# A change to a kernel

A Trainium2 kernel in raw Bass. Each change is traced through the code before it is run; then its result is given, and at the end why.

## The inputs

From the reference program:

~~~python
D_MODEL = 1024
BATCH = 1
SEQ = 256
DEPTH = 2
D_FF = 2816
EPS = 1e-6
NSA_HEADS = 8
NSA_KV_GROUPS = 2
HEAD_DIM = 64
NSA_WIDTH = NSA_HEADS * HEAD_DIM
KV_WIDTH = NSA_KV_GROUPS * HEAD_DIM
CMP_BLOCK = 32
CMP_STRIDE = 16
CMP_HIDDEN = 128
SLC_BLOCK = 64
RATIO = SLC_BLOCK // CMP_STRIDE
SLC_TOP_N = 16
WINDOW = 512
Q_BLOCK = 128
FORCE_BONUS = 1e4
CONV_WIDTH = 512
CONV_K = 3
IN_SIZES = (NSA_WIDTH, 3 * NSA_HEADS, KV_WIDTH, KV_WIDTH, KV_WIDTH, KV_WIDTH,
            KV_WIDTH, KV_WIDTH, CONV_WIDTH, CONV_WIDTH, CONV_WIDTH)
IN_COLS = sum(IN_SIZES)
IN_SPLITS = tuple(int(s) for s in np.cumsum(IN_SIZES)[:-1])
MIX_OUT = NSA_WIDTH + CONV_WIDTH
RWKV_HEAD = 64
RWKV_HEADS = D_MODEL // RWKV_HEAD
DECAY_LORA = 64
AAA_LORA = 64
GATE_LORA = 128
LNX_EPS = 64e-5
DEPTH_2 = 1
MEM_LEN = 256
SSD_HEADS = 16
SSD_HEAD_DIM = 64
SSD_INNER = SSD_HEADS * SSD_HEAD_DIM
SSD_GROUPS = 4
SSD_STATE = 128
SSD_CONV = 4
SSD_CHUNK = 128
ATT_HEADS = 16
ATT_HEAD_DIM = 64
KV_RANK = 256
def setup_inputs(seed=0):
    out = dict(first_inputs(seed))
    for name, value in second_inputs(seed + 1).items():
        if name != "x":
            out[name + "_2"] = value
    for name, value in third_inputs(seed + 2).items():
        if name != "x":
            out[name + "_3"] = value
    return out
def setup_inputs(seed=0):
    import zlib
    import numpy as np
    out = dict(_drawn_inputs(seed))
    spreads = {}
    factors = {'gla_b_gate_3': 3.42, 'gla_norm_3': 35.028, 'kv_norm_3': 23.006, 'swa_sinks_3': 64.0}
    for name, (base, spread) in spreads.items():
        noise = np.random.default_rng([zlib.crc32(name.encode()), seed]).standard_normal(out[name].shape)
        drawn = base * np.exp(spread * noise) if base else spread * noise
        out[name] = __import__('jax').numpy.asarray(drawn.astype(out[name].dtype))
    for name, factor in factors.items():
        out[name] = (out[name] * factor).astype(out[name].dtype)
    return out
~~~

## The kernel

This version passes the check below. Parts that the changes do not touch are left out, as marked.

~~~python
import itertools
from contextlib import ExitStack
import numpy as np
import concourse.bass as bass
from concourse import mybir
P = 128
D = 1024
FF = 2816
NF = FF // P
T1 = 256
T3 = 272
W3 = 320
# ... lines 13 to 28 left out
    at, out = 0, {}
# ... lines 30 to 33 left out
COLS, NCOL = table(
# ... lines 35 to 46 left out
def constants():
    c = np.zeros((P, NCST), np.float32)
    def put(name, a):
        at, n = CSTS[name]
# ... lines 51 to 67 left out
    low = [((ih // (2 * b) == jh // (2 * b)) & (ih % (2 * b) >= b) & (jh % (2 * b) < b)).astype(np.float32)
# ... lines 69 to 82 left out
    at = np.concatenate([np.arange(16, T3), np.arange(16)]).astype(np.float32)
    ang = at[None, :] * freq[:, None].astype(np.float32)
    cos, sin, turn = np.ones((P, T3), np.float32), np.zeros((P, T3), np.float32), np.zeros((P, P), np.float32)
# ... lines 86 to 97 left out
def bc(ap, *shape):
    full = list(ap.shape) + list(shape)
    for _ in shape:
        ap = ap.unsqueeze(len(ap.shape))
    return ap.broadcast_to(full)
# ... lines 103 to 110 left out
class Line:
    def __init__(self, e, own):
        self.e, self.own, self.n, self.top = e, own, 0, {}
    def wait_ge(self, h, v):
        if self.top.get(id(h), 0) < v:
            self.top[id(h)] = v
            self.e.wait_ge(h, v)
    def mark(self, inst):
        inst.then_inc(self.own, 1)
        self.n += 1
    def turn(self):
        self.wait_ge(self.own, self.n)
    def tt(self, o, a, b, op):
        return self.e.tensor_tensor(o, a, b, op)
    def ts(self, o, a, s1, s2, op0, op1=None):
        if s2 is None:
            return self.e.tensor_scalar(o, a, s1, None, op0)
        return self.e.tensor_scalar(o, a, s1, s2, op0, op1)
    def stt(self, o, a, s, b, op0, op1):
        return self.e.scalar_tensor_tensor(o, a, s, b, op0, op1)
    def cp(self, o, a):
        return self.e.tensor_copy(o, a)
# ... lines 133 to 136 left out
    def act(self, o, a, f, **kw):
        return self.e.activation(o, a, f, **kw)
    def mm(self, o, a, b, first=True, final=True, loose=False):
        return self.e.matmul(o, a, b, start=first, stop=final, skip_group_check=loose)
    def mm3(self, o, a, b, first=True, final=True, loose=False):
# ... lines 142 to 144 left out
    def tr(self, o, a, ident):
        return self.e.transpose(o, a, ident)
def p3(ap, k):
    return ap.rearrange("p (k t) -> p k t", k=k)
class Weights:
    def __init__(self, K):
        self.K, self.units = K, []
        K.at += (WPHASE - K.at) % ROW
        self.raw, at = K.place("raw", NRAW * UNIT)
# ... lines 154 to 158 left out
        self.his, self.before, self.last = [], [], {}
    def add(self, *aps, spare=None, at=()):
        first, at = len(self.units), list(at)
# ... lines 162 to 176 left out
    def col(self, w, k):
        return [x[:, k * P:(k + 1) * P] for x in self.views(w)]
# ... lines 179 to 184 left out
    def hi(self, act, upto):
        for w in range(self.at_act, min(upto, len(self.units))):
            act.wait_ge(self.landed[w % NRAW], 16 * (w // NRAW + 1))
            if self.before[w] is not None:
                act.wait_ge(*self.used(self.before[w]))
            r = w % NRAW * UNIT
            act.act(self.views(w)[0], self.raw[:, r:r + UNIT], ACT.Copy).then_inc(self.cvh, 1)
            self.at_act = w + 1
    def low(self, e, w):
        e.wait_ge(self.cvh, w + 1)
        r = w % NRAW * UNIT
        hi, lo = self.views(w)
        return e.tt(lo, self.raw[:, r:r + UNIT], hi.bitcast(F32), ALU.subtract)
    def lo(self, dve, upto):
        for w in range(self.at_dve, min(upto, len(self.units))):
            if w % 3 != 2:
                self.low(dve, w).then_inc(self.cvl, 1)
            self.at_dve = w + 1
    def lo_pool(self, pool, upto):
        for w in range(self.at_pool, min(upto, len(self.units))):
            if w % 3 == 2:
                self.low(pool, w).then_inc(self.cvp, 1)
            self.at_pool = w + 1
# ... lines 208 to 212 left out
    def used(self, w):
        return self.done, w + 1
class K:
    def __init__(self, nc, ctx, d, out):
# ... lines 217 to 219 left out
        self.at = (nc.sbuf_base + 63) // 64 * 64
        self.W = Weights(self)
        self.par, self.parat = self.place("par", NPAR * SLOT)
        self.cst, self.cols, self.rows = [self.place(n, w)[0] for n, w in
                                          (("cst", NCST), ("cols", NCOL + P), ("rows", NROW))]
        self.xT = p3(self.place("xT", 8 * T3)[0][:, :], 8)
        h, at = self.place("hT_hi", 8 * T3)
        l, lat = self.place("hT_lo", 8 * T3)
        self.Hf, self.Lf = p3(h[:, :], 8), p3(l[:, :], 8)
        self.X = {T1: [self.even("h" + n, a, 8, T1) for n, a in (("h", at), ("l", lat))],
                  T3: [self.even("w" + n, a, 8, W3) for n, a in (("h", at), ("l", self.parat + 4 * P))],
                  "kv": [p3(self.alias("k" + n, a, 8 * T3)[:, :], 8) for n, a in (("h", at), ("l", lat))]}
        self.yT = p3(self.place("yT", 8 * T3)[0][:, :], 8)
        self.sq_, at = self.place("sq", 8 * T3)
        self.sq, self.sqR = p3(self.sq_[:, :], 8), {
            T1: self.even("sqr", at, 8, T1), T3: p3(self.alias("sqr3", at, 8 * T3)[:, :], 8)}
        self.rstd = p3(self.place("rstd", 3 * T3)[0][:, :], 3)
        self.tmp = p3(self.place("tmp", 4 * T3)[0][:, :], 4)
        self.small, _ = self.place("small", 464)
        self.NA = (nc.sbuf_usable_end - self.at) // 4 // 16 * 16
        self.A, self.Aat = self.place("arena", self.NA)
        self.banks = ctx.enter_context(nc.psum_tensor("ps", [P, 8, 512], F32))
        self.ps = [self.banks[:, i, :] for i in range(8)]
        self.ident, self.ones = self.c("ident"), self.c("ones")
# ... lines 244 to 247 left out
        at = self.at
        self.at += (4 * n + 63) // 64 * 64
        return self.nc.alloc_sbuf_tensor_at(name, [P, n], dt, offset=at), at
    def alias(self, name, at, n, dt=F32R):
# ... lines 252 to 261 left out
        def buf(n, *shape):
            v = self.A[:, pos[0]:pos[0] + n]
            pos[0] += n
            assert pos[0] <= self.NA, (pos[0], self.NA)
            if shape:
                names = "abcd"[:len(shape)]
                v = v.rearrange("p (%s) -> p %s" % (" ".join(names), " ".join(names)), **dict(zip(names, shape)))
            return v
# ... lines 270 to 285 left out
    def c(self, name, j=None, w=128):
        at, n = CSTS[name]
        if j is None:
            return self.cst[:, at:at + n]
        return self.cst[:, at + j * w:at + (j + 1) * w]
    def col(self, name, j):
        at = COLS[name][0] + j
        return self.cols[:, at:at + 1]
    def row(self, name):
        at, n = ROWS[name]
# ... lines 296 to 298 left out
class Enter:
    def __init__(self, K):
        self.K = K
# ... lines 302 to 305 left out
        K, W = self.K, self.K.W
# ... lines 307 to 315 left out
    def gains(self):
# ... lines 317 to 323 left out
        K, late = self.K, self.asked
# ... lines 325 to 329 left out
    def have(self, e):
        e.wait_ge(self.c2, 32)
# ... lines 332 to 341 left out
        self.K, self.prev, self.ol = K, prev, K.sem("out")
    def pe(self, pe):
        pass
    def act(self, act):
        for k in range(8):
            self.prev.upd_act(act, k)
# ... lines 348 to 357 left out
class Norm:
    def __init__(self, K, T, mult, add, bank, sq=None):
        self.K, self.T, self.mult, self.add, self.bank = K, T, mult, add, bank
        self.sq = K.sq if sq is None else sq
        self.sum, self.var, self.rs, self.spr = [K.sig(n, 1) for n in ("nsum", "nvar", "nrs", "nspr")]
# ... lines 363 to 365 left out
    def sums(self, pe, parts, first=True, final=True):
        K, ps = self.K, self.K.ps[self.bank]
# ... lines 368 to 376 left out
        ps = self.K.ps[self.bank]
# ... lines 378 to 389 left out
    def power(self, pool):
        half = self.K.c("half")
# ... lines 392 to 395 left out
    def spread(self, pe):
        K = self.K
        pe.wait_ge(*self.rs(0))
        for m, c, n in tiles(self.T):
            t = pe.mm(self.out[:, c:c + n], self.r[0:n, m:m + 1].broadcast_to([n, P]), K.ident[0:n, 0:n])
        t.then_inc(self.spr.h, 1)
# ... lines 402 to 404 left out
    def __init__(self, K, T, down, gain, j, half, over=None, sq=None):
        self.K, self.T, self.down, self.over = K, T, down, over
        self.sq = K.sq if sq is None else sq
        self.gain = lambda k: K.col(gain, j * 8 + k)
        f = 4.0 if half else 1.0
        self.norm = Norm(K, T, f / D, f * 1e-6, self.BANK, self.sq)
        self.y, self.ya, self.ysq, self.pr, self.xu = [
            K.sig(*a) for a in (("y", 6), ("ycopy", 2), ("ysq", 8), ("pair", 1), ("xu", 8))]
    def pe(self, pe):
        K, more = self.K, self.T == T3
        pe.wait_ge(*self.y(0))
        self.norm.sums(pe, [(0, self.pr(0)), (7, self.ysq(7))])
        K.hold(pe, 3, 6 if more else 4)
        self.norm.spread(pe)
        K.hold(pe, 3, 5)
    def act(self, act):
        K, T = self.K, self.T
        for n in range(8):
            act.wait_ge(*self.down.bank(n))
            act.act(self.sq[:, n, 0:T], self.down.ps(n)[:, 0:T], ACT.Square).then_inc(self.ysq.h, 1)
            if n in self.COPIED:
                act.act(K.yT[:, n, 0:T], self.down.ps(n)[:, 0:T], ACT.Copy).then_inc(self.ya.h, 1)
            if n in (1, 4):
                self.K.W.hi(act, self.down.upto(4 + n // 4))
    def added(self, dve, k, j):
        T = self.T
        return dve.tt(self.sq[:, k, 0:T], self.sq[:, k, 0:T], self.sq[:, j, 0:T], ALU.add)
    def dve(self, dve):
        K, T = self.K, self.T
# ... lines 434 to 460 left out
        K, T = self.K, self.T
# ... lines 462 to 472 left out
        self.K, self.T, self.down, self.n = K, T, down, n
        self.f = 2.0 if half else 1.0
        self.norm = Norm(K, T, 1.0 / D, self.f * self.f * 1e-5, 6)
        self.y, self.mn, self.yc, self.ysq, self.pr = [
            K.sig(*a) for a in (("y", 8), ("mean", 1), ("yc", 8), ("ysq", 8), ("pair", 3))]
# ... lines 478 to 480 left out
        K, T = self.K, self.T
# ... lines 482 to 489 left out
        K = self.K
        self.means(pe)
        K.hold(pe, 3, 7)
        for part, first, final, n in ((0, True, False, 2), (1, False, False, 2), (2, False, False, 1), (3, False, False, 0),
                                      (4, False, True, 4)):
# ... lines 495 to 498 left out
    def act(self, act):
        K, T = self.K, self.T
        K.W.hi(act, self.down.upto(5))
        for k in range(8):
            act.wait_ge(*self.yc(k))
            act.act(K.sq[:, k, 0:T], K.yT[:, k, 0:T], ACT.Square).then_inc(self.ysq.h, 1)
    def dve(self, dve):
        K, T = self.K, self.T
# ... lines 507 to 528 left out
        K, T = self.K, self.T
# ... lines 530 to 533 left out
        K, T = self.K, self.T
# ... lines 535 to 539 left out
class Lazy:
    def __init__(self, K, T, prev, gain, j, kept=True, led=False, bank=4):
        self.K, self.T, self.prev, self.led = K, T, prev, led
        self.X = K.X["kv" if led else T]
        self.lead = None
        self.gain = lambda k: K.col(gain, j * 8 + k)
        self.hh, self.hl, self.sq, self.pr = [K.sig(*a) for a in (("hh", 8), ("hl", 8), ("sq", 8), ("pair", 1))]
        if kept:
            self.rs = K.sig("rstd", 1)
        self.norm = Norm(K, T, 1.0 / D, 1e-6, bank)
        self.start = isinstance(prev, Enter)
        self.var, self.after = K.small[:, 0:3], 4e-6
    def act(self, act):
        K, T = self.K, self.T
# ... lines 554 to 574 left out
        K, T = self.K, self.T
# ... lines 576 to 589 left out
    def low(self, dve, k):
        K, T = self.K, self.T
        dve.stt(self.X[1][:, k, 0:T], K.xT[:, k, 0:T], self.gain(k), self.X[0][:, k, 0:T].bitcast(F32),
                ALU.mult, ALU.subtract).then_inc(self.hl.h, 1)
    def variance(self, dve):
        K, T = self.K, self.T
# ... lines 596 to 604 left out
        self.norm.variance(dve, then=(self.var, self.after))
    def pool(self, pool):
        self.prev.upd_pool(pool)
    def scale(self, act):
        act.wait_ge(*self.norm.spr(0))
        act.act(self.K.rstd[:, 2, 0:self.norm.T], self.norm.out, ACT.Copy).then_inc(self.rs.h, 1)
    def root(self, pool):
        self.norm.power(pool)
class Again(Lazy):
    def __init__(self, K, T, lead, gain, j):
        self.K, self.T, self.prev, self.lead = K, T, lead, lead
        self.X = K.X[T]
        self.gain = lambda k: K.col(gain, j * 8 + k)
        self.hh, self.hl, self.rs = [K.sig(*a) for a in (("hh", 8), ("hl", 8), ("rstd", 1))]
        self.norm, self.start = lead.entry.norm, False
    def act(self, act):
        for k in range(8):
            act.wait_ge(*self.lead.done(max(k, 1)))
            self.high(act, k)
        self.lead.empty(act)
# ... lines 625 to 631 left out
    def root(self, pool):
        self.lead.turned(pool, self.rs)
# ... lines 634 to 636 left out
        self.K, self.T, self.prev = K, T, prev
        self.hh, self.hl = K.sig("hh", 8), K.sig("hl", 8)
    def act(self, act):
        K, T = self.K, self.T
        self.prev.upd_act(act, 0)
        for k in range(8):
            if k < 7:
                self.prev.upd_act(act, k + 1)
            act.wait_ge(*self.prev.x(k))
            act.act(K.X[T][0][:, k, 0:T], K.xT[:, k, 0:T], ACT.Copy).then_inc(self.hh.h, 1)
    def dve(self, dve):
        K, T = self.K, self.T
# ... lines 649 to 660 left out
    def __init__(self, K, T, prev, gain, j=0, parts=True):
        self.K, self.T, self.prev, self.parts = K, T, prev, parts
        self.gain = lambda k: K.col(gain, j * 8 + k)
        self.sq, self.wh = K.sig("sq", 8), K.sig("whole", 8)
        if parts:
            self.hh, self.hl = K.sig("hh", 8), K.sig("hl", 8)
        self.norm = Norm(K, T, 1.0 / D, 1e-6, 4)
    def pe(self, pe):
        for k in range(8):
            self.norm.sums(pe, [(k, self.sq(k))], k == 0, k == 7)
            self.K.hold(pe, 3, 4 if k == 7 else 2 if self.T == T1 else 1)
        self.norm.spread(pe)
        self.K.hold(pe, 3, 4)
    def act(self, act):
        K, T = self.K, self.T
        for k in range(8):
            self.prev.upd_act(act, k)
            act.wait_ge(*self.prev.x(k))
            act.act(K.sq[:, k, 0:T], K.xT[:, k, 0:T], ACT.Square).then_inc(self.sq.h, 1)
        for k in range(8 * self.parts):
            act.wait_ge(*self.wh(k))
            act.act(K.X[T][0][:, k, 0:T], K.sq[:, k, 0:T], ACT.Copy).then_inc(self.hh.h, 1)
    def dve(self, dve):
        K, T = self.K, self.T
# ... lines 685 to 700 left out
class Down:
    BANKS = (6, 7, 0, 1, 2, 3, 4, 5)
    def __init__(self, K, T, name, src, nk, ready, free=None, spare=()):
        self.K, self.T, self.src, self.nk, self.ready, self.free = K, T, src, nk, ready, free
        self.u = K.W.add(*[K.d[name][j] for j in range(nk)], spare=spare, at=range(nk - len(spare), nk))
        self.after = self.u + nk
# ... lines 707 to 713 left out
    def bank(self, n):
        return self.fin(n) if n < 7 else self.K.W.used(self.u + self.nk - 1)
    def pe(self, pe):
        K, T, nk = self.K, self.T, self.nk
# ... lines 718 to 732 left out
    def act(self, act):
        for k in range(self.nk - 3):
            self.K.W.hi(act, min(self.u + k + self.ahead, self.upto(3)))
# ... lines 736 to 879 left out
class Evacs:
    def __init__(self, K, who):
        self.who = who
        self.by = {"A": K.sig("eva", who.count("A")), "D": K.sig("evd", who.count("D"))}
    def __call__(self, i):
        return self.by[self.who[i]](self.who[:i].count(self.who[i]))
    def h(self, i):
        return self.by[self.who[i]].h
class Param:
# ... lines 889 to 893 left out
    def view(self, i=0):
        off, w, p0, p1, _ = self.loads[i]
        return self.K.par[p0:p1, self.slot * SLOT + off:self.slot * SLOT + off + w]
# ... lines 897 to 899 left out
    def have(self):
        return self.K.sem(self.name), self.v
class Mixer:
# ... lines 903 to 910 left out
    def first(self, pe, u, banks, src, T, high, low):
# ... lines 912 to 923 left out
class Nsa(Mixer):
# ... lines 925 to 963 left out
    def bank(self, j):
# ... lines 965 to 1026 left out
    def scores(self, pe, w):
# ... lines 1028 to 1079 left out
    def values(self, pe, w):
# ... lines 1081 to 1094 left out
    def out(self, w):
        return self.K.ps[(7, 4)[w % 2]][:, 0:P]
# ... lines 1097 to 1328 left out
class Rwkv(Mixer):
    C0 = float(np.exp(np.float64(-0.5)))
    EVERY, HOPS, NB, NS = 5, 23, 8, 5
    def __init__(self, K, entry, exit_):
# ... lines 1333 to 1350 left out
        hf, lf, y, sq, tmp = [flat(v) for v in (K.Hf, K.Lf, K.yT, K.sq, K.tmp)]
# ... lines 1352 to 1368 left out
        sg = K.own
# ... lines 1370 to 1474 left out
    def pe_hop(self, pe, i, s):
# ... lines 1476 to 1524 left out
        elif s < 14:
            lv, half = (s - 4) // 2, (s - 4) % 2
# ... lines 1527 to 1595 left out
    def values(self, pe, i):
# ... lines 1597 to 1662 left out
    def act_hop(self, act, i, s):
        K, ps, C0 = self.K, self.K.ps, self.C0
        ln, sl = i % 2, i % self.NS
        if s == 0:
# ... lines 1667 to 1673 left out
            act.act(self.pc[sl], ps[1][:, 256:260].rearrange("p (u c) -> p u c", u=2), ACT.Exp,
                    scale=-C0).then_inc(self.xe.h, 1)
# ... lines 1676 to 1692 left out
        elif s in (15, 18):
# ... lines 1694 to 1696 left out
            act.act(self.compact(self.kk, i)[q], self.Sb(i, 0)[q, 256:512].rearrange("p (x j) -> p x j", x=4), ACT.Copy,
                    scale=-1.0).then_inc(self.ue.h, 1)
# ... lines 1699 to 1796 left out
    def dve_hop(self, dve, i, s):
# ... lines 1798 to 1833 left out
        elif s < 14:
            lv, half = (s - 4) // 2, (s - 4) % 2
# ... lines 1836 to 1863 left out
        elif s == 20:
            var = self.var[ln]
# ... lines 1866 to 1911 left out
    def pool_hop(self, pool, i, s):
# ... lines 1913 to 1941 left out
        elif s == 20:
# ... lines 1943 to 1950 left out
            var = self.var[ln]
# ... lines 1952 to 1961 left out
class Hybrid(Mixer):
    def __init__(self, K, entry, exit_):
# ... lines 1964 to 1966 left out
        d, sg = K.d, K.own
        self.pt = Param(K, 0, (0, 256, 0, P, d["tokw"]), (256, 512, 0, P, d["kidx"]))
        cols = [("xbc", 16), ("z_2", 8), ("g_ssd", 8), ("ckv", 2), ("qidx", 8)]
# ... lines 1970 to 2034 left out
    def bank(self, j):
# ... lines 2036 to 2199 left out
    def index(self, pe, h):
        o = 64 * (h % 2)
        b = self.K.ps[6 + h % 2]
        if h > 1:
            pe.wait_ge(*self.ir(h - 2))
        for m in range(2):
            t = pe.mm(b[:, m * P:m * 256 + P], self.qi[o:o + 64, h // 2, m * P:(m + 1) * P],
                      self.ki[o:o + 64, 0:P * (m + 1)])
        t.then_inc(self.is_.h, 1)
# ... lines 2209 to 2242 left out
    def scores(self, pe, w):
# ... lines 2244 to 2270 left out
    def values(self, pe, w):
# ... lines 2272 to 2701 left out
class Mem(Mixer):
    def __init__(self, K, entry, exit_):
        K.begin()
        self.K, self.entry = K, entry
        d, sg = K.d, K.own
# ... lines 2707 to 2725 left out
    def bank(self, j):
# ... lines 2727 to 2766 left out
    def scores(self, pe, w):
# ... lines 2768 to 2775 left out
    def turn(self, pe, w):
        pe.wait_ge(*self.pr(w))
        if w > 1:
            pe.wait_ge(*self.pta(w - 2))
        for c in range(2):
            t = pe.tr(self.K.ps[w % 2][:, c * P:(c + 1) * P], self.S[:, w, c * P:(c + 1) * P], self.K.ident)
        t.then_inc(self.tr.h, 1)
    def values(self, pe, w):
# ... lines 2784 to 2792 left out
    def act(self, act):
# ... lines 2794 to 2796 left out
        for j in range(17):
# ... lines 2798 to 2808 left out
            if j > 9 and j % 2 == 0:
                for w in (j - 10, j - 9):
                    mx, den = self.st[w]
                    act.wait_ge(*self.mx(w))
                    act.act(self.S[:, w, :], ps[2 + w % 2][:, 0:T1], ACT.Exp, bias=mx, accum_out=den).then_inc(self.ex.h, 1)
        for w in range(8):
            act.wait_ge(*self.tr(w))
            act.act(self.PT[:, w], ps[w % 2][:, 0:T1].rearrange("p (c t) -> p c t", c=2), ACT.Copy).then_inc(self.pta.h, 1)
            W.hi(act, self.u + 16 + w + 6)
        for m in range(2):
            act.wait_ge(*(self.vf(1) if m == 0 else W.used(self.u + 23)))
# ... lines 2820 to 2828 left out
    def dve(self, dve):
# ... lines 2830 to 2848 left out
        for m in range(2):
            dve.wait_ge(*self.vf(2 * m))
            dve.cp(self.V[:, m, 0:512], ps[4 + 2 * m][:, :]).then_inc(self.ve.h, 1)
        for w in range(8):
# ... lines 2853 to 2855 left out
            dve.tt(K.X[T1][1][:, 2 * h:2 * h + 2, c], ps[w % 4][:, 0:T1].rearrange("p (i t) -> p i t", i=2),
                   K.X[T1][0][:, 2 * h:2 * h + 2, c].bitcast(F32), ALU.subtract).then_inc(self.ol.h, 1)
# ... lines 2858 to 2860 left out
    def early_act(self, act):
        act.wait_ge(*self.pm.have())
# ... lines 2863 to 2865 left out
    def early_dve(self, dve):
        mem = p3(self.pm.view(), 8)
        dve.wait_ge(*self.pm.have())
# ... lines 2869 to 2876 left out
    def probs(self, dve, w):
# ... lines 2878 to 2882 left out
        dve.ts(s, s, den, None, ALU.mult).then_inc(self.pr.h, 1)
# ... lines 2884 to 2896 left out
class Enter3:
# ... lines 2898 to 2907 left out
    def pe(self, pe):
        pass
    def act(self, act):
        pass
    def dve(self, dve):
        K = self.K
        dve.wait_ge(*self.pm.have())
        dve.cp(K.xT[:, :, T1:T3], p3(self.pm.view(), 8)).then_inc(self.mc.h, 1)
# ... lines 2916 to 2928 left out
    def upd_pool(self, pool):
        self.prev.upd_pool(pool)
# ... lines 2931 to 2948 stand in the diff
        y = flat(K.yT)
# ... lines 2950 to 2958 stand in the diff
        self.kt, self.kte = sg("gl_kt", 3), sg("gl_kte", 3)
        self.ic, self.sd, self.zero = sg("gl_inc", 16), sg("gl_s", 16), sg("gl_z", 1)
        self.am, self.ac, self.om, self.oq, self.osm, self.ov, self.orr, self.osp, self.osc, self.on, self.og, self.oh, self.ol = [
            sg("gl_" + x, 4) for x in ("am", "ac", "om", "oq", "osum", "ovar", "opow", "ospr", "oscl", "on", "og", "oh", "ol")]
        spare = [K.alias(f"gls{i}", K.Aat + 4 * (K.start(20 * T, WPHASE) + UNIT * i), UNIT)[:, :] for i in range(3)]
        self.down = Down(K, T, "gla_out", self.mix, 8, lambda k: self.ol(k // 2), spare=spare)
        self.exit = exit_(self.down)
# ... lines 2966 to 3002 stand in the diff
        self.down.pe(pe)
# ... lines 3004 to 3021 stand in the diff
            t.then_inc(self.kt.h, 1)
    def step(self, pe, c):
        m, o, n = self.CH[c]
        for x in range(3):
# ... lines 3026 to 3038 stand in the diff
            t = pe.mm(b[0:n, m * P:m * P + n], self.k[:, h, c:c + n], self.q[:, h, c:c + n])
        t.then_inc(self.am.h, 1)
    def obanks(self, h):
        return [self.K.ps[4 + h % 2 * 2 + i] for i in range(2)]
    def out(self, pe, h):
        pe.wait_ge(*self.ac(h))
        pe.wait_ge(*self.sd(15))
        if h > 1:
            pe.wait_ge(*self.on(h - 2))
# ... lines 3048 to 3056 left out
    def sums(self, pe, h):
        K = self.K
        pe.wait_ge(*self.oq(h))
        pe.wait_ge(*(self.ov(h - 1) if h else self.ac(3)))
# ... lines 3061 to 3065 left out
    def spread(self, pe, h):
        K = self.K
        pe.wait_ge(*self.orr(h))
        if h:
            pe.wait_ge(*self.osc(h - 1))
        for m, c, n in TILES:
# ... lines 3072 to 3113 stand in the diff
                if h:
                    act.wait_ge(*self.osm(h - 1))
# ... lines 3116 to 3133 stand in the diff
        act.wait_ge(*self.og(h))
        act.act(self.mix[0][:, 2 * h:2 * h + 2, 0:T3], self.os[:, h % 3], ACT.Copy).then_inc(self.oh.h, 1)
    def dve(self, dve):
        K, W, ps, ev, T = self.K, self.K.W, self.K.ps, self.ev, T3
# ... lines 3138 to 3198 stand in the diff
        t.then_inc(self.d2.h, 1)
    def rest(self, dve):
        en = self.en
        bl = en[:, :, 0:T1].rearrange("p j (c t) -> p j c t", c=4)
        dve.wait_ge(*self.d2(0))
        for j in range(4):
            dve.tt(self.gk[:, j, 0:T1].rearrange("p (c t) -> p c t", c=4), bc(bl[:, j, :, 63], 64), bl[:, j], ALU.subtract)
        dve.tt(self.gk[:, :, T1:T3], bc(en[:, :, T3 - 1], 16), en[:, :, T1:T3], ALU.subtract).then_inc(self.d4.h, 1)
    def state(self, dve, c):
        m, o, n = self.CH[c]
# ... lines 3209 to 3215 stand in the diff
            else:
                dve.wait_ge(*self.sd(i - 4))
                t = dve.stt(self.S[c][:, h, :], self.S[c - 1][:, h, :], self.eb[:, h, at:at + 1], p, ALU.mult, ALU.add)
            t.then_inc(self.sd.h, 1)
    def masked(self, dve, h):
# ... lines 3221 to 3225 left out
        for m, c, n in TILES:
            t = dve.e.copy_predicated(self.att[0:n, h % 2, m, 0:n], mi[0:n, 0:n], self.K.ps[2][0:n, m * P:m * P + n])
        t.then_inc(self.ac.h, 1)
# ... lines 3229 to 3235 stand in the diff
        dve.wait_ge(*self.osc(h))
        if h > 2:
            dve.wait_ge(*self.ol(h - 3))
        for i in range(2):
            t = dve.stt(self.os[:, h % 3, i, :], self.obanks(h)[i][:, 0:T], K.col("gla_norm_3", i),
                        K.rstd[:, h % 2, 0:T], ALU.mult, ALU.mult)
        t.then_inc(self.on.h, 1)
    def low(self, dve, h):
        dve.wait_ge(*self.oh(h))
        dve.tt(self.mix[1][:, 2 * h:2 * h + 2, 0:T3], self.os[:, h % 3],
               self.mix[0][:, 2 * h:2 * h + 2, 0:T3].bitcast(F32), ALU.subtract).then_inc(self.ol.h, 1)
    def pool(self, pool):
        K, W = self.K, self.K.W
        pool.wait_ge(*K.enter.loaded())
# ... lines 3250 to 3272 stand in the diff
    def __init__(self, K, n, name, sig, T):
        self.K, self.T = K, T
        self.qs, self.rm, self.t1, self.t2 = [sig(name + "_" + s, n) for s in ("in", "rot", "cos", "sin")]
    def pe(self, pe, j, src, bank):
        pe.wait_ge(*self.qs(j))
        pe.mm(bank[:, 0:self.T], self.K.c("turn"), src).then_inc(self.rm.h, 1)
# ... lines 3279 to 3281 left out
    def dve(self, dve, j, t2, bank, sin):
        dve.wait_ge(*self.rm(j))
        dve.tt(t2, bank[:, 0:self.T], sin, ALU.mult).then_inc(self.t2.h, 1)
        dve.wait_ge(*self.t2(j))
        dve.wait_ge(*self.t1(j))
class Shared(Mixer):
# ... lines 3288 to 3303 left out
    def pe(self, pe):
        K, W, T = self.K, self.K.W, T3
        for k in range(8):
            pe.wait_ge(*self.entry.hl(k))
# ... lines 3308 to 3323 left out
    def values(self, pe):
        K = self.K
        for j in range(2):
            pe.wait_ge(*self.vf(j))
            pe.wait_ge(*self.ke(j))
# ... lines 3329 to 3335 left out
    def act(self, act):
        self.entry.act(act)
    def empty(self, act):
        for j in range(4):
            act.wait_ge(*self.K.W.used(self.u + j))
            act.act(self.fm[:, j, :], self.K.ps[2 + j][:, 0:T3], ACT.Copy).then_inc((self.rope.qs if j < 2 else self.vf).h, 1)
    def kept(self, act):
        K, r = self.K, self.entry.norm.r
        act.wait_ge(*self.entry.norm.rs(0))
        act.wait_ge(*self.tv(0))
        act.act(self.V[0:16, 2, :], K.ps[5][0:16, 0:256], ACT.Copy, scale=r[0:16, 2:3]).then_inc(self.v0.h, 1)
# ... lines 3347 to 3352 left out
    def keys(self, dve, rs):
        K, ps = self.K, self.K.ps
        K.enter.have(dve)
        dve.wait_ge(*rs(0))
        dve.tt(self.sin, K.c("sin"), K.rstd[:, 2, 0:T3], ALU.mult).then_inc(self.ts.h, 1)
        dve.wait_ge(*self.ts(0))
        for j in range(2):
# ... lines 3360 to 3365 left out
            t.then_inc(self.ke.h, 1)
# ... lines 3367 to 3374 left out
    def turned(self, pool, rs):
        pool.wait_ge(*rs(0))
        pool.tt(self.cos, self.K.c("cos"), self.K.rstd[:, 2, 0:T3], ALU.mult).then_inc(self.tc.h, 1)
# ... lines 3378 to 3388 left out
class Swa(Mixer):
    SINK = (144, 159)
    def __init__(self, K, entry, exit_):
        K.begin()
        self.K, self.entry = K, entry
        sg, T = K.own, T1
# ... lines 3395 to 3452 left out
    def scores(self, pe, w):
# ... lines 3454 to 3478 left out
    def out(self, w):
        return self.K.ps[5 + w % 2][:, 0:P]
    def values(self, pe, w):
# ... lines 3482 to 3574 left out
    def masked(self, e, u, to, mask, done):
        e.wait_ge(*self.pta(2 * u + 1))
        if u > 1:
            e.wait_ge(*self.pv(2 * u - 3))
        e.tt(to[:, u % 2, :].rearrange("p (r t) -> p r t", r=2),
             self.PT[:, (2 * u + 1) % 4, :].rearrange("p (r t) -> p r t", r=2),
             bc_mid(self.K.c(mask), 2), ALU.mult).then_inc(done.h, 1)
# ... lines 3582 to 3596 left out
    def probs(self, dve, w):
# ... lines 3598 to 3602 left out
        dve.tt(s, s, bc(den, 144), ALU.mult).then_inc(self.pr.h, 1)
    def pool(self, pool):
# ... lines 3605 to 3608 left out
        if self.u:
            pool.wait_ge(*W.used(self.u - 1))
# ... lines 3611 to 3632 left out
def build(K, stages):
# ... lines 3634 to 3638 left out
    def rms(gain, j, half, scaled, sq=None):
        return lambda down: RmsExit(K, K.T, down, gain, j, half, K.small[:, 0:3] if scaled else None, sq)
# ... lines 3641 to 3652 left out
    plan = [
        lambda p: ffn1(p, "l0_ffn1"),
        lambda p: Nsa(K, Full(K, T1, p, "l0_mix_pre_g"), rms("l0_mix_post_g", 0, False, False, K.Hf)),
        lambda p: ffn1(p, "l0_ffn2"),
        lambda p: ffn1(p, "l1_ffn1"),
        lambda p: Rwkv(K, Full(K, T1, p, "l1_mix_pre_g", parts=False), rms("l1_mix_post_g", 0, False, False)),
        lambda p: ffn1(p, "l1_ffn2"),
        lambda p: ffn2(p, "ffn1", 1),
        lambda p: Hybrid(K, Split(K, T1, p), layer(2, False)),
        lambda p: Mem(K, Split(K, T1, p), layer(3, False)),
# ... lines 3663 to 3669 stand in the diff
        lambda p: Swa(K, Lazy(K, T1, p, "norm_gains_3", 8, False), rms("norm_gains_3", 9, False, False, K.Hf)),
        lambda p: ffn3(p, 1, 1),
# ... lines 3672 to 3675 left out
def program(nc, arrays, stages):
    d = {n: nc.dram_tensor("in_" + n, a.shape, F32, kind="ExternalInput").ap() for n, a in arrays.items()}
    out = nc.dram_tensor("out_0", (D // P, P, T1), F32, kind="ExternalOutput").ap()
# ... lines 3679 to 3731 left out
def layout(v):
    d = {"x": tiled(v["x"][0]), "cst": constants(), "meta_tokens_3": tiled(v["meta_tokens_3"])}
    cols = np.zeros((P, NCOL + P), np.float32)
# ... lines 3735 to 3757 left out
    part = lambda i: w[:, c[i]:c[i + 1]]
# ... lines 3759 to 3775 left out
    part = lambda i: w[:, c[i]:c[i + 1]]
# ... lines 3777 to 3808 left out
~~~

## The check

Each version is built for the chip and then run in the instruction-level simulator with its race detector on. The run must end, and the outputs must be finite and agree with the reference within bounds. A version can fail by a data race, a semaphore race, a deadlock, NaN or inf, wrong values, a read of memory that it has not written, or a refusal by the build. The simulator fills memory that was never written with NaN and refuses most reads of bytes that still belong to an earlier tile. The race detector takes semaphore waits and drains, with what follows from them, as order. Queue order serves between TensorE's matmuls and transposes, except in the row-tile case below; on another engine it does not order a compute instruction's write after an earlier compute instruction's read, whatever the distance. It also counts as data races, when nothing orders them, two engines on one PSUM bank and 32-partition quadrant, reads included; two matmuls from different row tiles of one tiling mode into one bank and quadrant; and two Pool instructions in which different Q7 cores both read or both write the same 16 partitions, the cores being counted from each operand's start partition. A wait on an engine's compute instruction covers its earlier compute instructions. Most reads of SBUF or PSUM bytes last written under another tensor's name are refused, padding included.

## Change 1, to the kernel above

~~~diff
--- before.py
+++ after.py
@@ -2931,18 +2931,20 @@
 TILES = ((0, 0, P), (1, P, P), (2, T1, 16))
 class Gla(Mixer):
     CH = ((2, 0, 16), (0, 0, 64), (0, 64, 64), (1, 0, 64))
-    OUT, SUM, SPR, GATE, HI, LO = (15, 16, 18, 19), (16, 17, 19, 20), (17, 18, 20, 21), (18, 19, 21, 23), (19, 20, 22, 24), (20, 21, 23, 24)
+    OUT, SUM, SPR = (19, 20, 21, 22), (20, 21, 22, 23), (21, 22, 23, 24)
     def __init__(self, K, entry, exit_):
         K.begin()
         self.K, self.entry = K, entry
         d, sg, T = K.d, K.own, T3
+        self.gains = COLS["norm_gains_3"][0] + 16
+        entry.after = 1e-6
         self.pl = Param(K, 1, (1024, 128, 0, P, d["gla_lr"]), (1152, 512, 0, 16, d["gla_gate"]))
-        self.u = K.W.add(*[d["gla_v"][j] for j in range(8)], *[d["gla_qk"][(j + 4) % 8] for j in range(8)],
-                         *[d["gla_r"][j] for j in range(8)])
+        self.u = K.W.add(*[d["gla_v"][j] for j in range(8)], *[d["gla_r"][j] for j in range(4)],
+                         *[d["gla_qk"][(j + 4) % 8] for j in range(8)], *[d["gla_r"][j] for j in range(4, 8)])
         buf = K.carve(0)
         self.q, self.k, self.gk, self.eb, self.en = [buf(4 * T, 4, T) for _ in range(5)]
         self.v, self.sr, self.ke = buf(3072, 3, 1024), buf(8 * T, 8, T), buf(1536, 3, 512)
-        self.att, self.lr, self.fm = buf(6 * P, 2, 3, P), buf(T), buf(2 * T, 2, T)
+        self.att, self.lr, self.fm = buf(6 * P, 2, 3, P), buf(T), buf(4 * T, 4, T)
         flat = lambda v: v.rearrange("p k t -> p (k t)")
         self.S = [x.rearrange("p (h c) -> p h c", h=4)
                   for x in (buf(1024), flat(self.gk)[:, 0:1024], flat(K.tmp)[:, 0:1024], flat(self.en)[:, 0:1024])]
@@ -2950,9 +2952,11 @@
         self.o2 = p3(y[:, 0:2 * T], 2)
         self.os = y[:, 2 * T:8 * T].rearrange("p (s i t) -> p s i t", s=3, i=2)
         self.r = [K.small[:, 304 + 4 * h:307 + 4 * h] for h in range(4)]
+        self.r2 = K.small[:, 320:323]
         self.mix = (K.sqR[T], K.over("glal", K.pos[0], 8, T))
         buf(8 * T)
-        self.ev = Evacs(K, "A" * 8 + "D" * 8 + "A" * 8)
+        self.ev = Evacs(K, "A" * 8 + "D" * 16)
+        self.wf, self.rr, self.si = sg("gl_wl", 1), sg("gl_r2", 1), sg("gl_silu", 4)
         self.lrm, self.lrc, self.gm, self.gb = sg("gl_lr", 1), sg("gl_lrc", 1), sg("gl_gm", 4), sg("gl_gb", 4)
         self.d1, self.d2, self.d3, self.d4, self.d5, self.d6 = [sg("gl_d" + str(i), 1) for i in range(6)]
         self.vt, self.vte, self.vtp = sg("gl_vt", 8), sg("gl_vte", 2), sg("gl_vtp", 4)
@@ -2966,37 +2970,42 @@
         self.next = len(K.W.units)
     def pe(self, pe):
         K, ps, ev, T = self.K, self.K.ps, self.ev, T3
-        self.entry.pe(pe)
-        self.first(pe, self.u, ps[0:2], K.X[T], T, self.entry.hh, self.entry.hl)
+        norm = self.entry.norm
+        self.first(pe, self.u, ps[0:4], K.X[T], T, self.entry.hh, self.entry.hl)
         wl, wg = p3(self.pl.view(0), 8), self.pl.view(1)
-        pe.wait_ge(*self.pl.have())
+        pe.wait_ge(*self.wf(0))
         for k in range(8):
-            t = pe.mm(ps[6][0:16, 0:T], wl[:, k, :], K.sq[:, k, 0:T], k == 0, k == 7)
+            t = pe.mm(ps[5][0:16, 0:T], wl[:, k, :], K.xT[:, k, 0:T], k == 0, k == 7)
         t.then_inc(self.lrm.h, 1)
-        for j in range(2, 24):
-            pe.wait_ge(*ev(j - 2))
+        norm.sums(pe, [(0, self.entry.pr(0))])
+        for q in range(4):
+            self.turn_v(pe, q)
+        norm.spread(pe)
+        for j in range(4, 24):
+            pe.wait_ge(*ev(j - 4 if j < 6 else j - 2))
             self.lin(pe, self.u + j, ps[j % 2], K.X[T], T)
-            if 1 < j < 10:
-                self.turn_v(pe, j - 2)
-            if j in (2, 3):
+            if j in (4, 5):
                 pe.wait_ge(*self.lrc(0))
-                for i in ((0, 1, 2), (3,))[j - 2]:
+                for i in ((0, 1, 2), (3,))[j - 4]:
                     if i == 3:
                         pe.wait_ge(*self.gb(0))
                     pe.mm(ps[5 + (i + 1) % 3][:, 0:T], wg[:, i * P:(i + 1) * P], self.lr[0:16, :]).then_inc(self.gm.h, 1)
-            if j == 12:
+            if 4 < j < 9:
+                self.turn_v(pe, j - 1)
+            if j == 16:
                 self.turn_k(pe)
-            if j in (13, 14):
-                self.step(pe, 2 * (j - 13))
-                self.step(pe, 2 * (j - 13) + 1)
-            if 12 < j < 17:
-                self.scores(pe, j - 13)
+            if j in (17, 18):
+                self.step(pe, 2 * (j - 17))
+                self.step(pe, 2 * (j - 17) + 1)
+            if 16 < j < 21:
+                self.scores(pe, j - 17)
             if j in self.SPR:
                 self.spread(pe, self.SPR.index(j))
+            if j in self.SUM:
+                self.sums(pe, self.SUM.index(j))
             if j in self.OUT:
                 self.out(pe, self.OUT.index(j))
-            if j in self.SUM:
-                self.sums(pe, self.SUM.index(j))
+        self.spread(pe, 3)
         pe.wait_ge(*ev(22))
         pe.wait_ge(*ev(23))
         pe.wait_ge(*self.on(3))
@@ -3004,18 +3013,18 @@
         self.exit.pe(pe)
     def turn_v(self, pe, q):
         K = self.K
-        pe.wait_ge(*self.ev(q))
+        pe.wait_ge(*self.ev(q if q else 3))
         if q == 4:
             pe.wait_ge(*self.vte(0))
             pe.wait_ge(*self.vtp(1))
         for m, c, n in TILES:
-            t = pe.tr(K.ps[2 + m][0:n, q % 4 * P:(q % 4 + 1) * P], self.fm[:, q % 2, c:c + n], K.ident)
+            t = pe.tr(K.ps[2 + m][0:n, q % 4 * P:(q % 4 + 1) * P], self.fm[:, q % 4, c:c + n], K.ident)
         t.then_inc(self.vt.h, 1)
     def turn_k(self, pe):
         K = self.K
         pe.wait_ge(*self.vte(1))
         pe.wait_ge(*self.vtp(3))
-        pe.wait_ge(*self.ev(11))
+        pe.wait_ge(*self.ev(15))
         for m, c, n in TILES:
             for j in range(4):
                 t = pe.tr(K.ps[2 + m][0:n, j * P:(j + 1) * P], self.gk[:, j, c:c + n], K.ident)
@@ -3026,13 +3035,16 @@
             pe.wait_ge(*self.kte(x))
         for h in range(4):
             i = 4 * c + h
-            if i > 1:
-                pe.wait_ge(*self.sd(i - 2))
-            pe.mm(self.K.ps[5 + i % 2][:, 0:256], self.ke[o:o + n, m, h * P:(h + 1) * P],
+            if i > 5:
+                pe.wait_ge(*self.sd(i - 6))
+            pe.mm(self.grown(i), self.ke[o:o + n, m, h * P:(h + 1) * P],
                   self.v[o:o + n, m, h * 256:(h + 1) * 256]).then_inc(self.ic.h, 1)
+    def grown(self, i):
+        at = i // 3 % 2 * 256
+        return self.K.ps[5 + i % 3][:, at:at + 256]
     def scores(self, pe, h):
         b = self.K.ps[2]
-        pe.wait_ge(*self.ev(12 + h))
+        pe.wait_ge(*self.ev(16 + h))
         if h:
             pe.wait_ge(*self.ac(h - 1))
         for m, c, n in TILES:
@@ -3072,42 +3084,38 @@
             t = pe.mm(K.ps[3][:, c:c + n], self.r[h][0:n, m:m + 1].broadcast_to([n, P]), K.ident[0:n, 0:n])
         t.then_inc(self.osp.h, 1)
     def act(self, act):
-        K, W, ps, ev, T = self.K, self.K.W, self.K.ps, self.ev, T3
+        K, W, ps, T = self.K, self.K.W, self.K.ps, T3
         self.entry.act(act)
-        for j in range(24):
-            if j in (6, 10):
-                i = (j - 6) // 4
-                act.wait_ge(*self.vt(4 * i + 3))
-                act.act(self.v[:, 0, 512 * i:512 * i + 512], ps[2][:, :], ACT.Copy).then_inc(self.vte.h, 1)
-            if j == 6:
-                self.gates_ln(act)
-            if not 8 <= j < 16:
-                act.wait_ge(*W.used(self.u + j))
-                p = ps[j % 2][:, 0:T]
-                if 1 < j < 8:
-                    act.wait_ge(*self.vt(j - 2))
-                t = act.act(self.fm[:, j % 2, :], p, ACT.Copy) if j < 8 else act.act(self.sr[:, j - 16, :], p, ACT.Silu)
-                t.then_inc(ev.h(j), 1)
+        for j in range(4):
+            self.evac(act, j, ps[j])
+        W.hi(act, self.u + 7)
+        self.entry.scale(act)
+        self.values(act, 0)
+        for j in range(4, 24):
+            if j < 8:
+                act.wait_ge(*self.vt(j - 4))
+                self.evac(act, j, ps[j % 2])
             W.hi(act, self.u + j + 6)
-            if j == 4:
+            if j == 5:
                 self.gates(act)
-            if j == 7:
+            if j == 9:
+                self.values(act, 1)
+            if j == 10:
                 act.wait_ge(*self.d2(0))
-                act.act(self.eb, self.en, ACT.Exp).then_inc(self.d3.h, 1)
-            if j == 8:
+                act.act(self.eb, self.en, ACT.Exp, scale=1.0 / 16).then_inc(self.d3.h, 1)
+            if j == 11:
                 act.wait_ge(*self.d4(0))
-                act.act(self.gk, self.gk, ACT.Exp).then_inc(self.d5.h, 1)
-                act.act(self.en, self.en, ACT.Exp, scale=-1.0).then_inc(self.d6.h, 1)
+                act.act(self.gk, self.gk, ACT.Exp, scale=1.0 / 16).then_inc(self.d5.h, 1)
+                act.act(self.en, self.en, ACT.Exp, scale=-1.0 / 16).then_inc(self.d6.h, 1)
             if j == 12:
+                self.silu(act, 0)
+                self.silu(act, 1)
+            if j == 16:
                 for m, c, n in TILES:
                     act.wait_ge(*self.kt(m))
                     act.act(self.ke[0:n, m, :], ps[2 + m][0:n, :], ACT.Copy).then_inc(self.kte.h, 1)
             if j in self.SPR:
-                h = self.SPR.index(j)
-                act.wait_ge(*self.osp(h))
-                if h > 1:
-                    act.wait_ge(*self.on(h - 2))
-                act.act(K.rstd[:, h % 2, 0:T], ps[3][:, 0:T], ACT.Copy).then_inc(self.osc.h, 1)
+                self.scales(act, self.SPR.index(j))
             if j in self.OUT:
                 h = self.OUT.index(j)
                 act.wait_ge(*self.om(h))
@@ -3116,18 +3124,37 @@
                 for i in range(2):
                     t = act.act(self.o2[:, i, :], self.obanks(h)[i][:, 0:T], ACT.Square)
                 t.then_inc(self.oq.h, 1)
-            if j in self.HI:
-                self.part(act, self.HI.index(j))
+            if j in (21, 23):
+                self.silu(act, 2 + (j - 21) // 2)
+            if j > 21:
+                self.part(act, j - 22)
+        self.scales(act, 3)
+        self.part(act, 2)
         self.part(act, 3)
         self.down.act(act)
         self.exit.act(act)
         W.hi(act, self.next + 5)
+    def evac(self, act, j, p):
+        act.wait_ge(*self.K.W.used(self.u + j))
+        act.act(self.fm[:, j % 4, :], p[:, 0:T3], ACT.Copy).then_inc(self.ev.h(j), 1)
+    def values(self, act, i):
+        act.wait_ge(*self.vt(4 * i + 3))
+        act.wait_ge(*self.rr(0))
+        act.act(self.v[:, 0, 512 * i:512 * i + 512], self.K.ps[2][:, :], ACT.Copy, scale=self.r2[:, 0:1]).then_inc(self.vte.h, 1)
+    def silu(self, act, h):
+        act.wait_ge(*self.ev((9, 11, 21, 23)[h]))
+        s = self.sr[:, 2 * h:2 * h + 2, :]
+        act.act(s, s, ACT.Silu).then_inc(self.si.h, 1)
+    def scales(self, act, h):
+        act.wait_ge(*self.osp(h))
+        if h > 1:
+            act.wait_ge(*self.on(h - 2))
+        act.act(self.K.rstd[:, h % 2, 0:T3], self.K.ps[3][:, 0:T3], ACT.Copy).then_inc(self.osc.h, 1)
     def gates(self, act):
         act.wait_ge(*self.gb(3))
         act.mark(act.act(self.eb, self.gk, ACT.Abs))
         act.turn()
         act.mark(act.act(self.eb, self.eb, ACT.Exp, scale=-1.0))
-    def gates_ln(self, act):
         act.turn()
         act.act(self.eb, self.eb, ACT.Ln, bias=1.0).then_inc(self.d1.h, 1)
     def part(self, act, h):
@@ -3138,61 +3165,73 @@
         self.entry.dve(dve)
         K.enter.have(dve)
         dve.e.memset(self.att, 0.0).then_inc(self.zero.h, 1)
-        for j in range(24):
-            if j in (6, 10):
-                i = (j - 6) // 4
-                dve.wait_ge(*self.vt(4 * i + 3))
-                for m, n in ((1, P), (2, 16)):
-                    dve.cp(self.v[0:n, m, 512 * i:512 * i + 512], ps[2 + m][0:n, :]).then_inc(self.vtp.h, 1)
-            if 8 <= j < 16:
+        W.lo(dve, self.u + 6)
+        dve.wait_ge(*self.entry.norm.rs(0))
+        for n, a, b in ((P, 0, 2), (16, 2, 3)):
+            r = self.entry.norm.r[0:n, a:b]
+            t = dve.tt(self.r2[0:n, a:b], r, r, ALU.mult)
+        t.then_inc(self.rr.h, 1)
+        self.spilled(dve, 0)
+        dve.wait_ge(*self.lrm(0))
+        dve.wait_ge(*self.entry.rs(0))
+        dve.tt(self.lr[0:16, :], ps[5][0:16, 0:T], K.rstd[0:16, 2, 0:T], ALU.mult).then_inc(self.lrc.h, 1)
+        for j in range(4, 24):
+            if j in (4, 5):
+                for i in ((0, 1, 2), (3,))[j - 4]:
+                    dve.wait_ge(*self.gm(i))
+                    dve.ts(self.gk[:, i, :], ps[5 + (i + 1) % 3][:, 0:T], K.col("gla_b_gate_3", i), None,
+                           ALU.add).then_inc(self.gb.h, 1)
+            if j > 7:
                 dve.wait_ge(*W.used(self.u + j))
                 p = ps[j % 2][:, 0:T]
-                if j < 12:
-                    c = j - 8
+                if 12 <= j < 16:
+                    c = j - 12
                     dve.wait_ge(*self.d5(0))
                     dve.wait_ge(*self.d6(0))
                     dve.tt(self.k[:, c, :], p, self.en[:, c, :], ALU.mult)
                     t = dve.tt(self.gk[:, c, :], self.gk[:, c, :], p, ALU.mult)
-                else:
-                    c = j - 12
+                elif 16 <= j < 20:
+                    c = j - 16
                     dve.wait_ge(*self.d3(0))
                     t = dve.stt(self.q[:, c, :], p, float(P ** -0.5), self.eb[:, c, :], ALU.mult, ALU.mult)
+                else:
+                    t = dve.tt(self.sr[:, j - 8 if j < 12 else j - 16, :], p, K.rstd[:, 2, 0:T], ALU.mult)
                 t.then_inc(ev.h(j), 1)
             W.lo(dve, self.u + j + 6)
-            if j == 1:
-                dve.wait_ge(*self.lrm(0))
-                dve.cp(self.lr[0:16, :], ps[6][0:16, 0:T]).then_inc(self.lrc.h, 1)
-            if j in (2, 3):
-                for i in ((0, 1, 2), (3,))[j - 2]:
-                    dve.wait_ge(*self.gm(i))
-                    dve.ts(self.gk[:, i, :], ps[5 + (i + 1) % 3][:, 0:T], K.col("gla_b_gate_3", i), None,
-                           ALU.add).then_inc(self.gb.h, 1)
-            if j == 6:
+            if j == 7:
                 self.decays(dve)
-            if j == 7:
+            if j == 8:
                 self.rest(dve)
-            if j in (13, 14):
-                self.state(dve, 2 * (j - 13))
-                self.state(dve, 2 * (j - 13) + 1)
-            if 12 < j < 17:
-                self.masked(dve, j - 13)
-            if j in self.LO:
-                self.low(dve, self.LO.index(j))
+            if j == 9:
+                self.spilled(dve, 1)
+            if j in (17, 18):
+                self.state(dve, 2 * (j - 17))
+                self.state(dve, 2 * (j - 17) + 1)
+            if 16 < j < 21:
+                self.masked(dve, j - 17)
             if j in self.SPR:
                 self.normed(dve, self.SPR.index(j))
             if j in self.SUM:
                 self.variance(dve, self.SUM.index(j))
+            if j > 21:
+                self.low(dve, j - 22)
+        self.normed(dve, 3)
+        self.low(dve, 2)
         self.low(dve, 3)
         self.down.dve(dve)
         self.exit.dve(dve)
         W.lo(dve, self.next + 5)
+    def spilled(self, dve, i):
+        dve.wait_ge(*self.vt(4 * i + 3))
+        dve.wait_ge(*self.rr(0))
+        for m, n in ((1, P), (2, 16)):
+            dve.ts(self.v[0:n, m, 512 * i:512 * i + 512], self.K.ps[2 + m][0:n, :], self.r2[0:n, m:m + 1], None,
+                   ALU.mult).then_inc(self.vtp.h, 1)
     def decays(self, dve):
         gk, en = self.gk, self.en
         dve.wait_ge(*self.d1(0))
         dve.wait_ge(*self.gb(3))
         dve.mark(dve.stt(gk, gk, 0.0, self.eb, ALU.min, ALU.subtract))
-        dve.turn()
-        dve.mark(dve.ts(gk, gk, 1.0 / 16, None, ALU.mult))
         dve.turn()
         for j in range(4):
             t = dve.e.tensor_tensor_scan(en[:, j, :], self.K.c("reset"), gk[:, j, :], 0.0, ALU.mult, ALU.add)
@@ -3209,7 +3248,7 @@
         at = (0, P, T1)[m] + o + n - 1
         for h in range(4):
             i = 4 * c + h
-            p = self.K.ps[5 + i % 2][:, 0:256]
+            p = self.grown(i)
             dve.wait_ge(*self.ic(i))
             if c == 0:
                 t = dve.cp(self.S[0][:, h, :], p)
@@ -3229,7 +3268,8 @@
     def variance(self, dve, h):
         dve.wait_ge(*self.osm(h))
         for n, a, b in ((P, 0, 2), (16, 2, 3)):
-            t = dve.ts(self.r[h][0:n, a:b], self.K.ps[2][0:n, 384 + a:384 + b], 1.0 / 256, 1e-6, ALU.mult, ALU.add)
+            t = dve.stt(self.r[h][0:n, a:b], self.K.ps[2][0:n, 384 + a:384 + b], 1.0 / 256, self.entry.var[0:n, a:b],
+                        ALU.mult, ALU.add)
         t.then_inc(self.ov.h, 1)
     def normed(self, dve, h):
         K, T = self.K, T3
@@ -3250,23 +3290,31 @@
         K.enter.tables(pool)
         self.pl.load(pool)
         self.entry.pool(pool)
-        for j in range(24):
+        wl = p3(self.pl.view(0), 8)
+        gains = K.cols[:, self.gains:self.gains + 8]
+        pool.wait_ge(*self.pl.have())
+        pool.tt(wl, wl, bc(gains, 16), ALU.mult).then_inc(self.wf.h, 1)
+        W.lo_pool(pool, self.u + 6)
+        self.entry.root(pool)
+        for j in range(4, 24):
             W.lo_pool(pool, self.u + j + 6)
             if j in self.SUM:
-                h = self.SUM.index(j)
-                r, half = self.r[h], K.c("half")
-                pool.wait_ge(*self.ov(h))
-                for n, a, b in ((P, 0, 2), (16, 2, 3)):
-                    t = pool.tt(r[0:n, a:b], r[0:n, a:b], half[0:n, :].broadcast_to([n, b - a]), ALU.pow)
-                t.then_inc(self.orr.h, 1)
-            if j in self.GATE:
-                self.gated(pool, self.GATE.index(j))
+                self.root(pool, self.SUM.index(j))
+            if j in self.SPR:
+                self.gated(pool, self.SPR.index(j))
+        self.gated(pool, 3)
         self.down.pool(pool)
         self.exit.pool(pool)
         W.lo_pool(pool, self.next + 5)
+    def root(self, pool, h):
+        r, half = self.r[h], self.K.c("half")
+        pool.wait_ge(*self.ov(h))
+        for n, a, b in ((P, 0, 2), (16, 2, 3)):
+            t = pool.tt(r[0:n, a:b], r[0:n, a:b], half[0:n, :].broadcast_to([n, b - a]), ALU.pow)
+        t.then_inc(self.orr.h, 1)
     def gated(self, pool, h):
         pool.wait_ge(*self.on(h))
-        pool.wait_ge(*self.ev(16 + 2 * h + 1))
+        pool.wait_ge(*self.si(h))
         o = self.os[:, h % 3]
         pool.tt(o, o, self.sr[:, 2 * h:2 * h + 2, :], ALU.mult).then_inc(self.og.h, 1)
 class Rope:
@@ -3663,7 +3711,7 @@
         lambda p: ffn2(p, "ffn2", 4),
         lambda p: Enter3(K, p),
         lambda p: ffn3(p, 0, 0),
-        lambda p: Gla(K, Full(K, T3, p, "norm_gains_3", 2), rms("norm_gains_3", 3, False, False, K.Hf)),
+        lambda p: Gla(K, Lazy(K, T3, p, "norm_gains_3", 2, bank=6), rms("norm_gains_3", 3, False, False, K.Hf)),
         lambda p: ffn3(p, 0, 1),
         lambda p: Shared(K, Lazy(K, T3, p, "kv_norm_3", 0, False, True, 6)),
         lambda p: ffn3(p, 1, 0),
~~~

### Trace

**Step 1. The diff, hunk by hunk.**
- Header: `OUT/SUM/SPR` move to (19..22), (20..23), (21..24); `GATE/HI/LO` go. New `self.gains`, `entry.after = 1e-6`. The unit order becomes v 8, r 4, k 4, q 4, r 4. `fm` grows from 2 to 4 slots.
- Names: `r2 = small[:, 320:323]`; signals `wf`, `rr`, `si`; `ev` becomes "A"*8 + "D"*16.
- `pe`: `first` uses `ps[0:4]`, the low-rank product goes to `ps[5]` from `K.xT`, the norm uses bank 6, and the per-j schedule moves.
- `turn_v`/`turn_k`: new `ev` indices, `q % 4`.
- `step`/`grown`: state products sit in bank `5 + i % 3`, half `i // 3 % 2`; the wait becomes `sd(i - 6)`.
- `act`: helpers `evac`, `values`, `silu`, `scales`; the exponentials take a scale of 1/16.
- `dve`: `r2`, scaled `lr`, scaled `sr`, `spilled`; the multiply by 1/16 leaves `decays`.
- `state` reads `grown(i)`; `variance` adds `entry.var`.
- `pool`: `wl` times gains, `entry.root`, `root`, `gated` on `si`.
- Plan: `Full` becomes `Lazy(..., bank=6)`.

**Step 2. Is the algebra kept without a normalised input?** With r the per-token rstd, `lr` gets `K.rstd[0:16, 2]` and `sr` gets `K.rstd[:, 2]` before Silu. `v` gets r squared, which supplies k's missing factor in both the scores and the state. q lacks r, so each output row is too small by 1/r. The output norm absorbs this if its epsilon is 1e-6/r², which `entry.after = 1e-6` and `entry.var` appear to give. `wl * gains` at offset 16 matches gain row 2 (2*8). The shapes are [P,8,16] on both sides. Values agree.

**Step 3. Unit order and slots.** j 8..11 write `sr` 0..3, j 20..23 write 4..7, j 12..15 are k through `(j+4)%8` = 4..7, and j 16..19 are q. `turn_k` waits `ev(15)` and `scores` waits `ev(16+h)`. Both match.

**Step 4. Decay scaling.** `en` is now 16 times larger, and `rest` subtracts unscaled values. The three exponentials carry 1/16, 1/16 and -1/16. No reader takes `en` raw besides these. Consistent.

**Step 5. Start of `pe`.** Units 0..3 land in banks 0..3. `turn_v(0)` waits `ev(3)`, so ACT has read banks 2 and 3 before the transposes write there. `lin` 4 waits `ev(0)`, 5 waits `ev(1)`, 6 waits `ev(4)`. The `fm` slot for j=4 is 0, and ACT waits `vt(0)`. Closed.

**Step 6. Banks 5 and 6 between the norm and the gates.** DVE reads `ps[5]` for `lr`, then `lrc`. ACT copies bank 7 in `entry.scale`, then `rs`; DVE waits `entry.rs(0)` before `lrc`. PE waits `lrc(0)` before gate products into banks 6, 7, 5. The fourth returns to bank 6 behind `gb(0)`. Every read is ordered.

**Step 7. `r2` and the spill.** DVE writes `r2[:, 0:2]` and `r2[0:16, 2:3]`, then `rr`. `values` reads column 0; `spilled` reads column 1 in full and column 2 on 16 partitions. All are written first, and both readers wait `rr(0)`. `turn_v(4)` waits `vte(0)` and `vtp(1)`, covering ACT on bank 2 and DVE on banks 3 and 4. Sound.

**Step 8. Does the opening deadlock?** Pool issues `wf` before `root`, PE sums after `wf`, and the spread waits for Pool's power. No printed wait points back. The call to `variance` would be inside `Lazy.dve`, whose body is left out.

**Step 9. The state products.** The old code was `if i > 1: pe.wait_ge(*self.sd(i - 2))` with banks 5 and 6: before a matmul entered a bank, DVE had finished with that bank. The new code:
`if i > 5: pe.wait_ge(*self.sd(i - 6))` and `at = i // 3 % 2 * 256`, `self.K.ps[5 + i % 3][:, at:at + 256]`.

By hand:
- i=0: bank 5, columns 0..255
- i=1: bank 6, columns 0..255
- i=2: bank 7, columns 0..255
- i=3: bank 5, columns 256..511, no `sd` wait
- i=4, 5: banks 6 and 7, upper halves, no `sd` wait
- i=6: bank 5, lower half, waits `sd(0)`
- i=15: bank 5, upper half, waits `sd(9)`

The bytes themselves are safe, since i=6 overwrites what DVE read for i=0.

**Step 10. Is the bank safe as well?** DVE at i=0 does `dve.wait_ge(*self.ic(0))`, then `dve.cp(self.S[0][:, 0, :], p)`, reading `ps[5][:, 0:256]` on all four quadrants. PE issues i=1, 2, 3 in the same `step(0)` loop. Its waits there are the `kte(x)` ones before the loop, which ACT raises before any product. Nothing makes matmul 3 wait for `sd(0)`, and DVE's read waits only for `ic(0)`. So the PE write to bank 5's upper half and the DVE read of its lower half are unordered.

The Trainium skill's PSUM page states that two engines on one bank and quadrant collide even at disjoint columns, and that guarding must be by bank and quadrant, not by address. The checker counts this as a race.

**Step 11. Could a later wait hide it?** At i=6 PE waits `sd(0)`, but DVE's read for i=3 in bank 5's upper half ends with `sd(3)`. The pair (write 6, read 3) is unordered too. At i=15 the wait is `sd(9)`, while the read for i=12 (bank 5, lower half) is unordered. The conflict recurs throughout.

**Step 12. The tail.** `out` waits `sd(15)` before using banks 4 to 7. At j=20 `sums(0)` waits `oq(0)` and `ac(3)`; at j=21 `spread(0)` waits `orr(0)`, which Pool raises at j=20 from `ov(0)`. ACT's `scales(0)` precedes its wait on `om(2)`, and `out(2)` waits `on(0)`, which follows `osc(0)`. The fourth spread, scale, normalisation and gate come after the loops on each engine. `gated(3)` waits `si(3)`, raised at ACT j=23 before `part(1)`. No cycle appears.

**Step 13. Space.** Arena growth is 2*272*4 = 2176 bytes. The printed pieces sum to 17552 floats, but `NA` cannot be formed from the printed lines.

**Step 14. Weighing.** The arithmetic, slots and tail hold. The fault is the half-bank rotation in `grown` with the wait relaxed to `sd(i - 6)`. It is unordered by construction, first met at i=3 against DVE's read for i=0, and no build rule or deadlock visible here comes earlier. The forecast is a data race reported on PSUM bank 5 between TensorE and VectorE.

Verdict before the run: it fails with a data race (chance of passing: 4 in 100).

### Result

The version failed with a data race.

~~~text
PsumBankConflict: PSUM bank conflict (core 0): DVE READ(ps) and the earlier PE WRITE(ps) both use PSUM bank 5, partitions 0-31, and nothing orders them: the earlier instruction is PE instruction #18326 and engine DVE is only synchronized with PE instructions through #18323.
Prior Instruction I-34784 :  PE Matmult out=[dt.float32@ps_set+2816:[[4096, 128], [1, 256]]] in=[dt.float32@arena_72_set+8256:[[18432, 16], [1, 256]], dt.float32@arena_72_set+12096:[[18432, 16], [1, 128]]] start_tensor_calc=True stop_tensor_calc=True tile_size=(32, 128) tile_position=(0, 0)  update:S[s_keysp]++1
Current Instruction I-11998 : DVE TensorCopy wait:S[s_keysp]>=4 out=[dt.float32@arena_72_set+14352:[[18432, 128], [1, 256]]] in=[dt.float32@ps_set+2560:[[4096, 128], [1, 256]]]  update:S[s_extra]++1
~~~

## Trying a fix

Steps 9 and 10 found it: PE #18326 writes `ps_set+2816` (i=3), DVE reads `ps_set+2560` (i=0), both bank 5, synchronized only through #18323. Repair: `sd(i - 3)`, one product per bank. Separately, `sums(0)` needs `ac(3)` before `out(1)` has read the `att` slot that `masked(3)` rewrites.

~~~diff
--- before.py
+++ after.py
@@ -3002,8 +3002,8 @@
             if j in self.SPR:
                 self.spread(pe, self.SPR.index(j))
+            if j in self.OUT:
+                self.out(pe, self.OUT.index(j))
             if j in self.SUM:
                 self.sums(pe, self.SUM.index(j))
-            if j in self.OUT:
-                self.out(pe, self.OUT.index(j))
         self.spread(pe, 3)
         pe.wait_ge(*ev(22))
@@ -3036,6 +3036,6 @@
         for h in range(4):
             i = 4 * c + h
-            if i > 5:
-                pe.wait_ge(*self.sd(i - 6))
+            if i > 2:
+                pe.wait_ge(*self.sd(i - 3))
             pe.mm(self.grown(i), self.ke[o:o + n, m, h * P:(h + 1) * P],
                   self.v[o:o + n, m, h * 256:(h + 1) * 256]).then_inc(self.ic.h, 1)
~~~

Every product now enters its bank after DVE finished the previous one there; the three banks stay, and `state` needs only `ic(i)`, so no cycle arises. With `out(1)` before `sums(0)`, `masked(3)` can free `ac(3)`; its guard is left out, likely a wait on `om(1)`. Later spreads, sums and squares still chain forward through j=23. The remaining risk is an untested race or wrong value after j=17, since the first run stopped there. Chance of passing: 84 in 100.

The patched version passed the check.

The pass confirms the pair of edits in the simulator; the patched version was not run on a chip. The `sd(i - 3)` wait cures the bank race without surplus order. It gives up the change's six products in flight for three, and the alternating halves now serve nothing. The try's "`state` needs only `ic(i)`" is not exact: after the first chunk `state` also waits `sd(i - 4)`, but DVE raised that itself earlier, so no cycle comes of it. The swap of `out` and `sums` was not tested alone. Its deadlock reading rests on a guess at left-out lines of `masked`, as the forecast says.

## Why change 1 failed

The deciding rule, stated by the check and by the Trainium skill's PSUM page, is that guarding goes by bank and quadrant. Before the change, `if i > 1: pe.wait_ge(*self.sd(i - 2))` with one product per bank, in `5 + i % 2`, protected these lines.

That page measures errors and wrong data on trn2 for a TensorE write against a VectorE read, even at disjoint columns, so on a chip the error, and most likely wrong data in the read, would be expected whenever the two overlap in time (not run).

The second matter, which no run showed, has its own rule: a two-slot buffer may be rewritten only after its last reader. `masked(3)` and `out(1)` share slot `h % 2` of `att`, and `sums(0)` waits `ac(3)`. With `sums(0)` queued before `out(1)`, either `masked(3)` waits for `out(1)` and the engines deadlock, or it does not and the slot is overwritten unread.

The trace in hindsight. The forecast before the run was right. Step 10 decided it, with the exact pair. Step 11's further pairs recount correctly, though the message names only step 10's pair.

Step 2 is false in "too small by 1/r": q lacks a factor r, so the row is 1/r times the true one. Its conclusion, epsilon 1e-6/r², stands.

Step 12 is false in "No cycle appears". It lists `sums(0)` at j=20 with its wait for `ac(3)`, but does not ask what `masked(3)` needs. The `att` slot it rewrites is read by `out(1)`, which the change put after `sums(0)` in the same j. Whether that would be a deadlock or an overwrite depends on left-out lines of `masked`; the bank race stopped the run first. Step 14 is false for the same reason where it says that the tail holds.

Steps 2 and 8 lean on `Lazy` bodies left out. The patched version's pass settles those doubts for the simulator, and the space doubt of step 13 too: the message's arena row is 18432 floats, above the 17552 summed.

To carry over. When PSUM results are packed two to a bank and the reuse wait is relaxed to match the byte slots, list the previous user of each bank, not of each half. Check that the writing engine waits for the reader of every earlier product in that bank and quadrant, or that this reader waits for the later write. When two calls on one engine change places, check that no wait in the first needs what the second releases.
